# A change to a kernel

A Trainium2 kernel in Tile. Each change is traced through the code before it is run; then its result is given, and at the end why.

## The inputs

From the reference program:

~~~python
D_MODEL = 1024
BATCH = 1
SEQ = 256
DEPTH = 1
CHUNK = 64
N_HEADS_A = 4
HEAD_DIM_A = 64
WIDTH_A = N_HEADS_A * 2 * HEAD_DIM_A
Q_BLOCK = 128
N_HEADS_B = 8
HEAD_DIM_B = 64
WIDTH_B = N_HEADS_B * HEAD_DIM_B
N_PREV_CHUNKS = 8
REL_CLIP = 128
IN_COLS = 3 * WIDTH_A + 3 * WIDTH_B + 2 * D_MODEL
N_EXPERTS = 32
TOP_K = 4
D_FF = 1024
SWIGLU_ALPHA = 1.702
SWIGLU_LIMIT = 7.0
EXPERT_BLOCK = 128
DEEPNORM_ALPHA = (2 * DEPTH) ** 0.25
DEEPNORM_BETA = (8 * DEPTH) ** -0.25
LN_EPS = 1e-5
DEPTH_2 = 2
CONV_DIM = D_MODEL // 2
CONV_WIDTH = 3
HG_HEADS = 4
HG_DK = 128
HG_DV = (D_MODEL // 2) // HG_HEADS
HG_FDIM = HG_HEADS * HG_DK
HG_WIDTH = HG_HEADS * HG_DV
SB_HEADS = 16
SB_HEAD_DIM = D_MODEL // SB_HEADS
SB_WIDTH = SB_HEADS * SB_HEAD_DIM
D_FF_2 = 4 * D_MODEL
N_EVEN = (DEPTH_2 + 1) // 2
N_ODD = DEPTH_2 // 2
AB_IN = 3 * CONV_DIM + 2 * HG_FDIM + 2 * HG_WIDTH
AB_MIX = CONV_DIM + HG_WIDTH
EPS = 1e-6
_drawn_inputs = setup_inputs
def setup_inputs(seed=0):
    out = dict(first_inputs(seed))
    for name, value in second_inputs(seed + 1).items():
        if name != "x":
            out[name + "_2"] = value
    return out
def setup_inputs(seed=0):
    import zlib
    import numpy as np
    out = dict(_drawn_inputs(seed))
    spreads = {}
    factors = {'b_gate': 8.0,
     'lambda_q1': 24.707,
     'lambda_k1': 3.845,
     'lambda_q2': 4.682,
     'lambda_k2': 6.963,
     'subln_w': 5.234,
     'rel_bias': 8.0,
     'w_branch_b': 2.9,
     'b_router': 8.0,
     'b_exp_in': 8.0,
     'b_exp_out': 8.0,
     'norm_mix_2': 4.687,
     'norm_mlp_2': 23.16,
     'hg_norm_2': 64.0,
     'lb_logits_2': 7.597,
     'q_norm_2': 200.0,
     'k_norm_2': 200.0,
     'w_qkv_2': 8.0,
     'w_out_c_2': 8.0}
    for name, (base, spread) in spreads.items():
        noise = np.random.default_rng([zlib.crc32(name.encode()), seed]).standard_normal(out[name].shape)
        drawn = base * np.exp(spread * noise) if base else spread * noise
        out[name] = __import__('jax').numpy.asarray(drawn.astype(out[name].dtype))
    for name, factor in factors.items():
        out[name] = (out[name] * factor).astype(out[name].dtype)
    return out
~~~

## The kernel

This version passes the check below. Parts that the changes do not touch are left out, as marked.

~~~python
import math
from contextlib import ExitStack
import concourse.bass as bass
import concourse.tile as tile
from concourse import mybir
from concourse.bass import ds
from concourse._compat import with_exitstack
F32 = mybir.dt.float32
F32R = mybir.dt.float32r
I32 = mybir.dt.int32
U32 = mybir.dt.uint32
AF = mybir.ActivationFunctionType
ALU = mybir.AluOpType
AX = mybir.AxisListType
ET = mybir.EngineType
NE = 32
# ... lines 17 to 44 left out
class Spare:
    def __init__(self, first, second):
        self.first, self.second = first, second
    def __getitem__(self, key):
        _, r, c = key
        if r == 0:
            return self.first[:, c]
        q = c.start // 1024
        return self.second[q][:, c.start - 1024 * q:c.stop - 1024 * q]
# ... lines 54 to 60 left out
):
    nc = tc.nc
    V, S, G, T = nc.vector, nc.scalar, nc.gpsimd, nc.tensor
    PSUM = bass.MemoryType.PSUM
    const = ctx.enter_context(tc.tile_pool(name="const", bufs=1))
    act = ctx.enter_context(tc.tile_pool(name="act", bufs=1))
    ring = ctx.enter_context(tc.tile_pool(name="ring", bufs=3))
    wsp = ctx.enter_context(tc.tile_pool(name="wsp", bufs=2))
    t2 = ctx.enter_context(tc.tile_pool(name="t2", bufs=8))
    accp = ctx.enter_context(tc.tile_pool(name="accp", bufs=5))
# ... lines 71 to 73 left out
    def bank(name="bank", tag="b"):
        return pp.tile([128, 512], F32, tag=tag, name=name)
    def tmp(name, n=512, dt=F32):
        return t2.tile([128, 512], dt, tag="t", name=name)[:, :n]
# ... lines 78 to 81 left out
    def rows_of(src, n, w=128):
        return bass.AP(tensor=src.tensor, offset=src.offset, ap=[[w, n], [1, w]])
    mark = {}
    fill = Fill()
    p1 = None
    keep = tc.keep_in_program_order
    x_tm = act.tile([128, 2, 1024], F32, name="x_tm")
# ... lines 89 to 91 left out
    facc = bcs
    jp = tmp("jp", 256, I32)
    keep(G.iota(jp, pattern=[[1, 256]], base=0, channel_multiplier=-1))
    ident = const.tile([128, 128], F32, name="ident")
# ... lines 96 to 98 left out
    def wload(src, shape_str, pool=None, parts=1, pin=False, **kw):
        s = (pool or ring).tile([128, 4096], F32, tag="w", name="w")
        n = 1
        for d in src.shape[1:]:
            n *= d
        view = s[:, 0:n].rearrange(shape_str, **kw)
        k = src.shape[1] // parts
        for i in range(parts):
            ins = nc.sync.dma_start(view[:, i * k:(i + 1) * k], src[:, i * k:(i + 1) * k])
            mark["SP"] = ins.ins
            if pin:
                keep(ins)
        return view
# ... lines 112 to 123 left out
    for src, r0, n in ((ln1_g, 16, 8), (ln1_b, 24, 8), (norm_mix_2, 32, 16),
                       (norm_mlp_2, 48, 16), (c_2, 64, 8), (conv_w_2, 72, 12), (hg_norm_2, 84, 4),
                       (lb_logits_2, 88, 12), (subln_w, 100, 1)):
# ... lines 127 to 139 left out
    def rsqrt(dst, src, eps, scale=1.0):
        n = dst.shape[1]
        v, y, u = small("rsq_v", n), small("rsq_y", n), small("rsq_u", n)
        V.tensor_scalar(v, src, scale, eps, op0=ALU.mult, op1=ALU.add)
        V.tensor_scalar(u.bitcast(I32), v.bitcast(I32), 1, None, op0=ALU.arith_shift_right)
# ... lines 145 to 149 left out
    def rsqrt_g(dst, src, eps, scale=1.0):
        n = dst.shape[1]
        v = small("rsq_v", n)
        V.tensor_scalar(v, src, scale, eps, op0=ALU.mult, op1=ALU.add)
# ... lines 154 to 161 left out
        mark["V"] = V.tensor_tensor(lo, src, hi.bitcast(F32), op=ALU.subtract).ins
# ... lines 163 to 165 left out
    def fm(src, evac, name, c0=0, n=8, tag="b"):
        for c in range(c0, c0 + n, 2):
# ... lines 168 to 171 left out
            last = evac(c, p)
# ... lines 173 to 175 left out
    def evac_affine(xh, xl, g, b, keep=None):
        def f(c, p):
            v = tmp("aff") if keep is None else two(keep, c)
            S.activation(v[:, 0:256], p[:, 0:256], AF.Identity, bias=b[:, c:c + 1], scale=g[:, c:c + 1])
            V.tensor_scalar(v[:, 256:512], p[:, 256:512], g[:, c + 1:c + 2], b[:, c + 1:c + 2],
                            op0=ALU.mult, op1=ALU.add)
            if xh is not None:
                return split(two(xh, c), two(xl, c), v)
        return f
    hold, ready, deferred = [], [], []
    def wsplit(ws, k, n0):
# ... lines 187 to 189 left out
        wl = wsp.tile([128, 2, 512], F32R, tag="wl", name="wl")
# ... lines 191 to 195 left out
    def gemm_a(xh, xl, wk, outs, first=True, last=True):
        n = len(wk)
        for i in range(0, n, 2):
            ws, k, n0, _ = wk[i]
            wh, wl = wsplit(ws, k, n0)
# ... lines 201 to 214 left out
    def gemm_b(xh, xl, ws, n0, outs):
        for k in range(0, 8, 2):
            wh, wl = wsplit(ws, k, n0)
            for j in range(2):
                z = k + j == 7
                for m in range(4):
# ... lines 221 to 226 left out
                    last = T.matmul(o, ls, xh[:, k + j, :], start=False, stop=z and m % 2 == 1, skip_group_check=True)
            fill.tick()
        return last.ins
    def whole(ws, n0=0, ks=range(8)):
        return [(ws, k, n0, k) for k in ks]
    def gemm_wide(ah, al, tiles, outs, side=iter(()), done=lambda n, t: None, cut=False):
        for i, (ws, c) in enumerate(tiles):
# ... lines 234 to 242 left out
    def gemm_tail(ah, al, ws, c, outs, first=False, done=lambda n, t: None, cut=True):
        for n in range(2):
# ... lines 245 to 247 left out
            wh, wl = wsplit(ws, 2, 512 * n)
# ... lines 249 to 266 left out
    ring2 = st2.enter_context(tc.tile_pool(name="ring2", bufs=4, reuse_waits="tile"))
    ring3 = st2.enter_context(tc.tile_pool(name="ring3", bufs=1, reuse_waits="tile"))
# ... lines 269 to 303 left out
    slot_i = const.tile([128, 64], F32, name="slot_i")
    G.iota(slot_i, pattern=[[1, 64]], base=0, channel_multiplier=0, allow_small_or_imprecise_dtypes=True)
# ... lines 306 to 356 left out
        V.tensor_reduce(le, lp, axis=AX.X, op=ALU.add)
# ... lines 358 to 380 left out
    def chain_a():
        ss = [small("ss", 4) for _ in range(2)]
        units = [(t, h) for t in range(2) for h in range(4)]
        held = {}
# ... lines 385 to 397 left out
        def second(u):
# ... lines 399 to 403 left out
            aT = tmp("aT", 256)
            S.copy(aT[:, :128 * (t + 1)], p[:, :128 * (t + 1)])
            held[u] = s, aT
        def third(u):
            t, h = u
            s, aT = held.pop(u)
            o = bank("oa")
            for kt in range(t + 1):
                T.matmul(o[:, 0:128], aT[:, kt * 128:(kt + 1) * 128], vA[:, kt, h * 128:(h + 1) * 128],
# ... lines 413 to 415 left out
        def fin(t):
# ... lines 417 to 419 left out
            V.tensor_tensor(o3, o3, r4[:, :, None].to_broadcast([128, 4, 128]), op=ALU.mult)
            p = bank("oaT")
            for h in range(4):
                T.transpose(p[:, h * 128:(h + 1) * 128], oA[:, t, h * 128:(h + 1) * 128], ident)
            v = tmp("oaS")
# ... lines 425 to 440 left out
    def chain_b():
        pT, held = {}, {}
        def first(j, t):
            nk, ps = scores(2, j, t)
            s = tmp("sB").rearrange("p (c k) -> p c k", c=2)
# ... lines 446 to 450 left out
            held[j, t] = s
        def second(j, t):
            s = held.pop((j, t))
            nk = 128 * (t + 1)
            if t == 0:
                pT[j] = [tmp("pT").rearrange("p (a q) -> p a q", a=2) for _ in range(2)]
            p = bank("bT")
            for c in range(2):
                for kt in range(t + 1):
                    T.transpose(p[:, c * 256 + kt * 128:c * 256 + (kt + 1) * 128],
                                s[:, c, kt * 128:(kt + 1) * 128], ident)
            for c in range(2):
                S.copy(pT[j][c][:, 0:t + 1, t * 128:(t + 1) * 128],
# ... lines 464 to 486 left out
    V.tensor_reduce(qsel, ident[:, 0:128:32], axis=AX.X, op=ALU.add)
# ... lines 488 to 493 left out
    def ada(items, late=True):
        def finish(l, j, acc, tag):
            v, hf = divmod(j, 2)
            p = bank("ada", tag)
            c = 8 * v + 4 * hf
            for q in range(4):
                T.matmul(p[:, q:q + 1], acc[:, q * 128:(q + 1) * 128], qsel, start=q == 0, stop=q == 3,
                         skip_group_check=True)
            V.tensor_tensor(modT[l][:, c:c + 4], p[:, 0:4], abT[:, 48 * l + c:48 * l + c + 4], op=ALU.add)
            if v in (1, 4) and hf:
# ... lines 504 to 506 left out
        def flush(h):
            if h[1] // 2 in (2, 5):
                pending.append(h)
            else:
                finish(*h)
        def load(l, j, i, pin=False):
            w = ada_ring[0](i)
            r = 128 * ada_ring[2]
            ins = nc.gpsimd.dma_start(w, ada_w_2[l, r * i:r * (i + 1), 512 * j:512 * (j + 1)]
                                      .rearrange("(k p) n -> p k n", p=128))
            if pin:
                keep(ins)
            return w
        held, got = [], None
        for n, (l, j, tag) in enumerate(items):
            if len(held) > 2:
                flush(held.pop(0))
            if late and n == len(items) - 1:
                while held:
                    flush(held.pop(0))
                yield
            if got is None:
                got = [load(l, j, i, True) for i in range(2)]
                yield
            kp = ada_ring[2]
            nxt = []
            pa = bank("adp", tag)
            for i in range(8 // kp):
                for r in range(kp):
                    k = kp * i + r
                    q = 32 * (k % 4)
                    T.matmul(pa[q:q + 32, :], silu_c[:, k:k + 1].to_broadcast([128, 32]), got[i][:, r, :],
                             start=k < 4, stop=k >= 4, skip_group_check=True)
                if i + 2 < 8 // kp:
                    got.append(load(l, j, i + 2))
                elif ada_ring[1] and n + 1 < len(items):
                    nxt.append(load(*items[n + 1][0:2], i + 2 - 8 // kp))
            acc = accp.tile([128, 512], F32, tag="a", name="adacc")
            S.copy(acc, pa)
            got = nxt or None
            held.append((l, j, acc, tag))
            yield
        for h in held:
            flush(h)
    late_rows = []
    def finish_rows(last=False):
        if last:
            late_rows.extend(gate_row(*h) for h in drain(iter(())))
        while late_rows:
            late_rows.pop(0)()
    def gate_cols(j):
        return gate[:, j // 6, 512 * (j % 2):512 * (j % 2) + 512]
    def gate_row(l, j, acc, tag):
        p = bank("ada", tag)
        g = gate_cols(j)
        keep(T.matmul(p, qsel.to_broadcast([128, 128]), acc, start=True, stop=True))
        return lambda: V.tensor_tensor(g, g, p, op=ALU.add)
    def drain_into(side):
        for _ in side:
            pass
    def drain(side):
        drain_into(side)
        taken = list(pending)
# ... lines 570 to 574 left out
    V.tensor_scalar(silu_c, silu_c, 1.0, None, op0=ALU.add)
# ... lines 576 to 586 left out
    _, kb_end = qk_block(w_kb, 3)
    with tc.issue_after(kb_end):
        for b, r in ((bias_b0, rtoe[:, 0:5, ::-1]), (bias_b1, rtoe[:, 5:8, ::-1])):
            S.copy(b, r)
# ... lines 591 to 596 left out
    rr = const.tile([128, 2, 32], F32, name="rr")
    gw = const.tile([128, 2, 32], F32, name="gw")
# ... lines 599 to 604 left out
    for k in range(8):
        T.matmul(pb[:, 0:32], vT[:, 24 + k:25 + k].to_broadcast([128, 128]), wr[:, k, :], start=k == 0, stop=k == 7)
    V.tensor_tensor(brt, brt, pb[:, 0:32], op=ALU.add)
    V.tensor_tensor(wr, wr, vT[:, 16:24, None].to_broadcast([128, 8, 32]), op=ALU.mult)
# ... lines 609 to 625 left out
    o = [banks("ba") for _ in range(2)]
# ... lines 627 to 630 left out
    o = [banks("bb") for _ in range(2)]
    gemm_wide(ohl[:, 1, 0], ohl[:, 1, 1], [(wb, 0)], o)
    next(ada0)
    for n in range(2):
        for t in range(2):
            m = tmp("mB")
# ... lines 637 to 641 left out
    wo = [wcols(w_out[0], 0, 1024, k0=4 * i, kc=4, pool=ring, pin=True) for i in range(2)]
    spread(ln1_g, ln1_b)
    o = [banks("wo") for _ in range(2)]
    def join(n, t):
        V.scalar_tensor_tensor(x_tm[:, t, 512 * n:512 * (n + 1)], x_tm[:, t, 512 * n:512 * (n + 1)], ALPHA, o[n][t],
                               op0=ALU.mult, op1=ALU.add)
    gemm_wide(xh, xl, [(wo[0], 0), (wo[1], 4)], o, done=join)
    lg = small("lg", 64).rearrange("p (t e) -> p t e", t=2)
    m8 = small("m8", 16).rearrange("p (t k) -> p t k", t=2)
    i8 = const.tile([128, 2, 8], U32, name="i8")
    f8 = small("f8", 16).rearrange("p (t k) -> p t k", t=2)
    Mr = const.tile([128, 2, 32], F32R, name="M")
    M = Mr.bitcast(F32)
    uor = tmp("uor", 256, F32R)
    ur, onr = uor[:, 0:128], uor[:, 128:256]
    V.tensor_copy(ur, u_lt)
    V.tensor_copy(onr, ones)
# ... lines 659 to 670 stand in the diff
    rs = small("ln1r", 2)
    for t in range(2):
        stats(x_tm[:, t], t, mv, "ln1")
        rsqrt_g(rs[:, t:t + 1], mv[:, t, 1:2], 1e-5)
        normed = V.tensor_scalar(x_tm[:, t], x_tm[:, t], mv[:, t, 0:1], rs[:, t:t + 1], op0=ALU.subtract, op1=ALU.mult).ins
    first_bias(0, 0)
    for t in range(2):
        for hf in range(2):
            p = bank("h1T")
            for c in range(4):
                keep(T.transpose(p[:, c * 128:(c + 1) * 128], x_tm[:, t, (4 * hf + c) * 128:(4 * hf + c + 1) * 128],
                                 ident))
            if hf:
                S.copy(h1T[2 * t + 1], p)
            else:
                V.tensor_copy(h1T[2 * t], p)
        if t == 0:
            with tc.issue_after(normed):
                V.tensor_tensor(h1[:, 0], x_tm[:, 0], bcs[:, 0], op=ALU.mult)
        for k in range(8):
            keep(T.matmul(pl[:, 32 * t:32 * t + 32], h1T[2 * t + k // 4][:, (k % 4) * 128:(k % 4 + 1) * 128], wr[:, k, :], start=k == 0,
# ... lines 692 to 696 left out
        V.tensor_scalar(Mr[:, t], slot_i[:, 0:32], f8[:, t, 0:1], None, op0=ALU.is_equal)
        for j in range(1, 4):
            V.scalar_tensor_tensor(Mr[:, t], slot_i[:, 0:32], f8[:, t, j:j + 1], M[:, t],
                                   op0=ALU.is_equal, op1=ALU.add)
    with tc.issue_after(mark["G"]):
        G.tensor_tensor(h1[:, 1], x_tm[:, 1], bcs[:, 0], op=ALU.mult)
        for t in (1, 0):
            G.tensor_tensor(h1[:, t], h1[:, t], bcs[:, 1], op=ALU.add)
    first_bias(0, 1)
    first_bias(1, 0)
    pr = bank("rank")
    keep(T.matmul(pr[:, 0:64], ur, Mr.rearrange("p t e -> p (t e)"), start=True, stop=False, skip_group_check=True))
    keep(T.matmul(pr[:, 32:64], onr, Mr[:, 0], start=False, stop=False, skip_group_check=True))
    keep(T.matmul(pr[:, 64:96], onr, Mr[:, 0], start=False, stop=False, skip_group_check=True))
    keep(T.matmul(pr[:, 64:96], onr, Mr[:, 1], start=False, stop=True, skip_group_check=True))
    V.scalar_tensor_tensor(rr, pr[:, 0:64].rearrange("p (t e) -> p t e", t=2), 1.0, M, op0=ALU.add, op1=ALU.mult)
    V.tensor_scalar(rr, rr, -1.0, None, op0=ALU.add)
    first_bias(1, 1)
    V.tensor_copy(cnt, pr[:, 64:96])
    st1.close()
    bo = []
    def load_bo():
        for n in range(2):
# ... lines 720 to 757 stand in the diff
        sel = tmp("sel", 256).rearrange("p (t s) -> p t s", t=2)
        for t in range(2):
            for a in range(n):
# ... lines 761 to 767 stand in the diff
                for t in range(2):
# ... lines 769 to 848 stand in the diff
    eg = small("eg", 64).rearrange("p (t e) -> p t e", t=2)
    gs = small("gs", 2)
    for t in range(2):
        S.activation(eg[:, t], lg[:, t], AF.Exp, bias=nm[:, t:t + 1])
        V.scalar_tensor_tensor(eg[:, t], eg[:, t], 1.0, M[:, t], op0=ALU.mult, op1=ALU.mult,
                               accum_out=gs[:, t:t + 1])
    gr = small("gr", 2)
    V.reciprocal(gr, gs)
    for t in range(2):
        V.tensor_scalar(gw[:, t], eg[:, t], gr[:, t:t + 1], None, op0=ALU.mult)
    def facc_init():
        next(ada0, None)
        with tc.issue_after(first_sel):
            for t in range(2):
                V.tensor_scalar(facc[:, t], h1[:, t], ALPHA, None, op0=ALU.mult)
    def ln2_rows():
        for i, v in enumerate((ln2_g, ln2_b)):
            for n in range(2):
                row = tmp("row")[0:1]
# ... lines 868 to 870 left out
                S.copy(x_tm[:, i, 512 * n:512 * (n + 1)], p)
    def out_bias():
        pg = bank("gT")
        for t in range(2):
            T.transpose(pg[0:32, t * 128:(t + 1) * 128], gw[:, t], ident)
        gT = tmp("gTs", 256)
        V.tensor_copy(gT[0:32], pg[0:32, 0:256])
        for t in range(2):
            for n in range(2):
                p = bank("fi")
                T.matmul(p, gT[0:32, t * 128:(t + 1) * 128], bo[n], start=True, stop=True)
                f = facc[:, t, n * 512:(n + 1) * 512]
# ... lines 883 to 892 left out
    def later_consts():
        G.iota(row_f, pattern=[[1, 1]], base=0, channel_multiplier=1, allow_small_or_imprecise_dtypes=True)
        nb = small("nb", 32)
        V.tensor_scalar(nb, cnt, float(CAP), None, op0=ALU.is_gt)
# ... lines 897 to 901 left out
        V.tensor_tensor(pre, cum, nb, op=ALU.subtract)
        ia = tmp("ia").rearrange("p (j e) -> p j e", j=16)
        ib = tmp("ib").rearrange("p (j e) -> p j e", j=16)
        jb = slot_i[:, 0:16, None].to_broadcast([128, 16, 32])
        V.tensor_tensor(ia, jb, pre[:, None, :].to_broadcast([128, 16, 32]), op=ALU.is_ge)
        V.tensor_tensor(ib, jb, cum[:, None, :].to_broadcast([128, 16, 32]), op=ALU.is_lt)
        V.tensor_tensor(ia, ia, ib, op=ALU.mult)
        V.tensor_tensor(ib, ia, slot_i[:, None, 0:32].to_broadcast([128, 16, 32]), op=ALU.mult)
        V.tensor_reduce(tab[:, 0], ib, axis=AX.X, op=ALU.add)
        V.tensor_tensor(ib, ia, pre[:, None, :].to_broadcast([128, 16, 32]), op=ALU.mult)
        V.tensor_reduce(tab[:, 1], ib, axis=AX.X, op=ALU.add)
        V.tensor_tensor(tab[:, 1], slot_i[:, 0:16], tab[:, 1], op=ALU.subtract)
# ... lines 914 to 916 left out
        jp2 = tmp("jp2", 128, I32)
        G.iota(jp2, pattern=[[1, 128]], base=0, channel_multiplier=-1)
        V.tensor_scalar(u_gt, jp2, 0.0, None, op0=ALU.is_lt)
        V.tensor_scalar(zmask, jp2, 0.0, NEG, op0=ALU.is_le, op1=ALU.mult)
        col = tmp("col", 128, I32)
# ... lines 922 to 924 left out
        for i, sh in enumerate((4, 3, 2, 1, 0)):
            ci, ri = tmp("ci", 128, I32), small("ri", 1).bitcast(I32)
# ... lines 927 to 930 left out
            V.tensor_scalar(masks[:, i, :], ci, rf, None, op0=ALU.is_equal)
        for i in range(4):
            V.tensor_tensor(masks[:, i, :], masks[:, i, :], masks[:, i + 1, :], op=ALU.subtract)
            V.tensor_tensor(masks[:, i, :], masks[:, i, :], u_lt, op=ALU.mult)
        lb = small("lb", 12).rearrange("p (a c) -> p a c", a=3)
        lmx = small("lmx", 4)
        lt = vT[:, 88:100].rearrange("p (a c) -> p a c", a=3)
        V.tensor_tensor(lmx, lt[:, 0], lt[:, 1], op=ALU.max)
        V.tensor_tensor(lmx, lmx, lt[:, 2], op=ALU.max)
        V.tensor_tensor(lb, lt, lmx[:, None, :].to_broadcast([128, 3, 4]), op=ALU.subtract)
        S.activation(lb, lb, AF.Exp)
        lsum = small("lsum", 4)
        V.tensor_tensor(lsum, lb[:, 0], lb[:, 1], op=ALU.add)
        V.tensor_tensor(lsum, lsum, lb[:, 2], op=ALU.add)
# ... lines 945 to 989 stand in the diff
        eo = nc.values_load(ti[0:1, ds(it, 1)], engines=(ET.SP,), min_val=0, max_val=NE - 1)
        cur = small("cur", 2)
        V.tensor_copy(cur, tab[:, :, ds(it, 1)].rearrange("p a o -> p (a o)"))
        oh = small("oh", 32)
        V.tensor_scalar(oh, slot_i[:, 0:32], cur[:, 0:1], None, op0=ALU.is_equal)
        e4, ohc = small("e4", 4), small("ohc", 4)
        V.tensor_scalar(e4[:, 0:1], cur[:, 0:1], 4.0, None, op0=ALU.mult)
        V.tensor_scalar(e4, slot_i[:, 0:4], e4[:, 0:1], None, op0=ALU.add)
        V.tensor_scalar(ohc, e4, row_f, None, op0=ALU.is_equal)
        sel2 = small("sel2", 64).rearrange("p (t e) -> p t e", t=2)
        rk, gk = small("rk", 2), small("gk", 2)
        for src, dst in ((rr, rk), (gw, gk)):
# ... lines 1002 to 1011 stand in the diff
    st3 = ExitStack()
    p3 = st3.enter_context(tc.tile_pool(name="p3", bufs=1, reuse_waits="tile"))
    xhl = p3.tile([128, 2, 8, 256], F32R, name="xhl3")
    xh, xl = xhl[:, 0], xhl[:, 1]
    def norm_fm(l, i, ws, side, tag="b", rtag="g", order=((0, 0), (0, 1), (1, 0), (1, 1)),
                early=False):
        ss = small("nss", 6).rearrange("p (t n) -> p t n", t=2)
        rs, v = small("nrs", 2), small("nv", 2)
        ps = [bank("nT", tag) for _ in range(4)]
        pb, rb = bank("rb", rtag), tmp("rb", 256)
        sp = [[wsp.tile([128, 2, 512], F32R, tag=w, name=w) for w in ("wh", "wl")] for _ in range(2)]
        ready.extend(sp)
        gates = drain(iter(()))
        rows = []
        if early:
            for q in range(2):
                keep(S.copy(sp[q][0], ws[:, 2 * q:2 * q + 2, 0:512]))
            rows.append(gate_row(*gates.pop(0)))
        for n, t in order:
            if (n, t) == order[2] and not early:
                keep(S.copy(sp[0][0], ws[:, 0:2, 0:512]))
            for cs in pieces(n, t, not early):
                cols = slice(n * 512 + cs.start, n * 512 + cs.stop)
                q = n + (cs.start > 0)
                keep(S.activation(h1[:, t, cols], xr[:, t, cols], AF.Square, scale=1.0 / 32.0,
                                  accum_out=ss[:, t, q:q + 1]))
        if not early:
            keep(S.copy(sp[1][0], ws[:, 2:4, 0:512]))
        for n, t in order:
            for c in range(4 * n, 4 * n + 4):
                keep(T.transpose(ps[c // 2][:, (c % 2) * 256 + t * 128:(c % 2) * 256 + (t + 1) * 128],
                                 xr[:, t, c * 128:(c + 1) * 128], ident))
        for t in range(2):
# ... lines 1045 to 1047 left out
            last = G.tensor_tensor(rs[:, t:t + 1], v[:, t:t + 1], mhalf, op=ALU.pow)
            half = slice(128 * t, 128 * (t + 1))
            keep(T.matmul(pb[:, half], rs[:, t:t + 1].to_broadcast([128, 128]), ident, start=t == 0, stop=t == 1,
                          skip_group_check=True))
        S.copy(rb, pb[:, 0:256])
        for g in gates:
            rows.append(gate_row(*g))
        with tc.issue_after(nv.ins):
            V.tensor_tensor(sp[0][1], ws[:, 0:2, 0:512], sp[0][0].bitcast(F32), op=ALU.subtract)
        with tc.issue_after(last.ins):
            last = G.tensor_tensor(sp[1][1], ws[:, 2:4, 0:512], sp[1][0].bitcast(F32), op=ALU.subtract)
        with tc.issue_after(last.ins):
            for l_, i_ in {(0, 0): ((0, 0), (0, 1)), (0, 1): ((1, 0),), (1, 0): ((1, 1),)}.get((l, i), ()):
# ... lines 1061 to 1066 left out
        for c in range(8):
            w = tmp("aff", 256)
# ... lines 1069 to 1073 left out
        late_rows.extend(rows)
    def resid(o, t, n, i, store=False):
        for cs in pieces(n, t):
            cols = slice(512 * n + cs.start, 512 * n + cs.stop)
            y = tmp("res")[:, 0:cs.stop - cs.start]
            V.tensor_tensor(y, o[:, cs], gate[:, i, cols], op=ALU.mult)
            xa = xr[:, t, cols]
            mark["x"] = V.tensor_tensor(xa, xa, y, op=ALU.add).ins
            if store:
                nc.sync.dma_start(out[0, t * 128:(t + 1) * 128, cols], xa)
    def mlp(l, last, w_first, items, then=lambda side: None):
        with tc.tile_pool(name="pm", bufs=2, reuse_waits="tile") as pm, tc.tile_pool(name="ram", bufs=2, reuse_waits="tile") as ram:
            ada_ring[:] = ada_pool(ram)
            acc = [[bank("acc") for _ in range(2)] for _ in range(2)]
            def up(f):
# ... lines 1089 to 1094 left out
                for m in range(2):
                    hv = tmp("hv")
                    S.activation(hv, o[m], AF.Relu)
                    V.tensor_tensor(hv, hv, hv, op=ALU.mult)
                    split(two(hh[:, 0], 2 * m), two(hh[:, 1], 2 * m), hv)
# ... lines 1100 to 1102 left out
            hh = up(0)
            for f in range(8):
                nh = up(f + 1) if f < 7 else None
# ... lines 1106 to 1108 left out
                if f == 7:
                    gemm_tail(hh[:, 0], hh[:, 1], w2, 0, acc, done=lambda n, t: resid(acc[n][t], t, n, 1, last))
                else:
                    for n in range(2):
                        gemm_a(hh[:, 0], hh[:, 1], whole(w2, 512 * n, range(4)), acc[n], first=f == 0, last=False)
# ... lines 1114 to 1127 left out
    def centre(t):
        for n in range(2):
            cols = slice(512 * n, 512 * (n + 1))
            V.scalar_tensor_tensor(xr[:, t, cols], sums[t, n], mv[:, t, 0:1], x_tm[:, 0, cols], op0=ALU.subtract,
                                   op1=ALU.mult)
    for t in range(2):
        st_ = small("ln2st", 12).rearrange("p (a k) -> p a k", a=2)
        for n in range(2):
            V.bn_stats(st_[:, n, :], sums[t, n])
        V.bn_aggr(mv[:, t, :], st_)
    rsqrt_g(rs, mv[:, :, 1], 1e-5)
    for t in range(2):
        centre(t)
        for n in range(2):
            cols = slice(512 * n, 512 * (n + 1))
            V.scalar_tensor_tensor(xr[:, t, cols], xr[:, t, cols], rs[:, t:t + 1], x_tm[:, 1, cols], op0=ALU.mult,
# ... lines 1144 to 1148 left out
    o = banks("hf")
# ... lines 1150 to 1155 left out
    keep(S.preload_act_table_set("natural_log_exp_and_others"))
# ... lines 1157 to 1166 left out
    for m in range(2):
        S.copy(two(hq, 2 * m), o[m])
# ... lines 1169 to 1178 left out
    def chain_h():
        G.memset(AT, 0.0)
        V.tensor_tensor(hE[:, :, 0:128], hb[:, :, 0:128], hb[:, :, 127:128].to_broadcast([128, 4, 128]),
# ... lines 1182 to 1189 left out
        S.copy(A01, p.rearrange("p (h t) -> p h t", h=4))
        yield
        for sz in (128, 64, 32, 16, 8, 4, 2):
            hs = sz // 2
            bv, E, M_, q_, k_ = [flat(a).rearrange("p (n s) -> p n s", s=sz) for a in (hb, hE, hM, hq, hk)]
            V.tensor_tensor(E, bv, bv[:, :, hs - 1:hs].to_broadcast([128, 1024 // sz, sz]), op=ALU.subtract)
# ... lines 1196 to 1206 left out
            if sz >= 32:
                for b in range(0, 128, sz):
                    lo_ = slice(b, b + hs)
                    S.copy(A8[lo_, :, b + hs:b + sz], p[lo_, :, b // 2:b // 2 + hs])
            else:
                i = {16: 0, 8: 1, 4: 2, 2: 3}[sz]
                n = 128 // sz
                V.copy_predicated(A8.rearrange("p a (n s) -> p a n s", s=sz)[:, :, :, hs:],
                                  upper(masks[:, i, :], sz)[:, None].to_broadcast([128, 8, n, hs]),
                                  p.rearrange("p a (n s) -> p a n s", s=hs))
            yield
        for t in range(2):
            p = pairs(t, hk, hq)
            V.copy_predicated(AT[:, t], masks[:, 4:5, :].to_broadcast([128, 4, 128]), p)
        yield
    def chain_out():
        s8, r8 = small("s8", 8), small("r8", 8)
        ybs = []
        for t in range(2):
# ... lines 1226 to 1232 left out
            sq = tmp("sq")
# ... lines 1234 to 1237 left out
            ybs.append(yb)
        yield
        rsqrt(r8, s8, 1e-6, 1.0 / 128.0)
        for t in range(2):
            yb = ybs[t].rearrange("p (h d) -> p h d", h=4)
            V.tensor_tensor(yb, yb, r8[:, 4 * t:4 * t + 4, None].to_broadcast([128, 4, 128]), op=ALU.mult)
        yield
        for t in range(2):
            p = bank("ybT")
            for h in range(4):
                T.transpose(p[:, h * 128:(h + 1) * 128], ybs[t][:, h * 128:(h + 1) * 128], ident)
# ... lines 1249 to 1255 left out
    def hg_cols(c0, name, w=None, wide=False):
        w = wcols(w_in_ab_2[0], c0, 512) if w is None else w
# ... lines 1258 to 1296 left out
        V.tensor_tensor(cvs[m], cvs[m], o[m], op=ALU.mult)
        split(two(yh, 2 * m), two(yl, 2 * m), cvs[m])
    def proj_out(l, ah, al, w, order, side):
        tiles = [(wcols(w, 0, 1024, k0=4 * i, kc=4), 4 * i) for i in order]
# ... lines 1301 to 1346 left out
    def chain_s(hf):
# ... lines 1348 to 1364 left out
        held = {}
        def first(c):
            Z = zp.tile([128, 2, 384], F32, tag="Z", name="Z")
# ... lines 1368 to 1400 left out
        def third(c):
            Z, _ = held.pop(c)
# ... lines 1403 to 1446 left out
def kernel(**inputs):
# ... lines 1448 to 1454 left out
    for name in _INS:
        a = _np.ascontiguousarray(inputs[name])
        arrays[f"in_{name}_dram"] = a
        args.append(nc.dram_tensor(f"in_{name}_dram", a.shape, _mybir.dt.from_np(a.dtype), kind="ExternalInput").ap())
    for i, (shape, dtype) in enumerate(_OUTS):
        dt = _mybir.dt.from_np(_np.dtype(dtype))
        args.append(nc.dram_tensor(f"out_{i}_dram", shape, dt, kind="ExternalOutput").ap())
# ... lines 1462 to 1465 left out
~~~

## The check

Each version is built for the chip and then run in the instruction-level simulator with its race detector on. The run must end, and the outputs must be finite and agree with the reference within bounds. A version can fail by a data race, a semaphore race, a deadlock, NaN or inf, wrong values, a read of memory that it has not written, or a refusal by the build. The simulator fills memory that was never written with NaN and refuses most reads of bytes that still belong to an earlier tile. Tile gives a tile its slot at its first write; tiles of one tag take their slots in the order in which the code first writes them, while other ready work may be reordered; a deadlock over slots is found when the kernel is built.

## Change 1, to the kernel above

~~~diff
--- before.py
+++ after.py
@@ -659,12 +659,15 @@
     bi = accp.tile([128, 512], F32, tag="a", name="bi")
     keep(nc.sync.dma_start(bi, b_exp_in[0].rearrange("e (q n) -> (e q) n", q=4)))
     first_acc = [(bank("pg", "g"), bank("pu", "g")) for _ in range(2)]
-    def expert_bias(p, oh, q, pin=lambda i: i, halves=(0, 1)):
+    def bias_sel(oh):
+        return oh
+    def expert_bias(p, oh, half, pin=lambda i: i, halves=(0, 1)):
         for hv in halves:
-            pin(T.matmul(p[64 * hv:64 * hv + 64, :], oh[:, q + hv:q + hv + 1].to_broadcast([128, 64]), bi,
+            q = 2 * half + hv
+            pin(T.matmul(p[64 * hv:64 * hv + 64, :], oh[:, q:q + 1].to_broadcast([128, 64]), bi,
                          start=True, stop=False))
-    def first_bias(e, i, halves=(0, 1)):
-        expert_bias(first_acc[e][i], ident[:, 4 * e:4 * e + 4], 2 * i, keep, halves)
+    def first_bias(e, i):
+        expert_bias(first_acc[e][i], ident[:, 4 * e:4 * e + 4], i, keep)
     pl = bank("lg")
     h1T = [tmp("h1T") for _ in range(4)]
     mv = small("ln1mv", 4).rearrange("p (t k) -> p t k", t=2)
@@ -720,38 +723,38 @@
             bo.append(accp.tile([128, 512], F32, tag="a", name="bo")[0:32])
             nc.gpsimd.dma_start(bo[n], b_exp_out[0, :, 512 * n:512 * (n + 1)])
     n_tile = [0]
-    def w_exp(e, only2=False):
-        wi = w_exp_in[0, e] if isinstance(e, int) else w_exp_in[0, ds(e, 1)].rearrange("o k n -> (o k) n")
-        wo_ = w_exp_out[0, e] if isinstance(e, int) else w_exp_out[0, ds(e, 1)].rearrange("o k n -> (o k) n")
-        def pick():
-            if only2:
-                return ring3
-            m = n_tile[0]
-            n_tile[0] += 1
-            return ((ring2, ring, ring2, ring2, ring, ring3, ring, ring2) if m < 16 else
-                    (ring2, ring, ring2, ring2, ring, ring2, ring3, ring))[m % 8]
-        def tin(i):
-            return wload(wi[i * 256:(i + 1) * 256, :].rearrange("(p r) n -> p r n", r=2), "p (r n) -> p r n", r=2,
-                         pool=pick(), pin=not only2 and n_tile[0] <= 8,
-                         parts=2 if isinstance(e, int) and e == NE - 1 and i > 1 else 1)
-        def tout(i):
-            return wload(wo_[i * 512:(i + 1) * 512, :].rearrange("(p r) n -> p r n", r=4), "p (r n) -> p r n", r=4,
-                         pool=pick(), pin=not only2 and n_tile[0] <= 8,
-                         parts=4 if isinstance(e, int) and e == NE - 1 and i == 1 else 1)
-        def spare():
-            src = wi[512:768, :].rearrange("(p r) n -> p r n", r=2)
-            a = x_tm.rearrange("p t n -> p (t n)")
-            b = [wsp.tile([128, 1024], F32, tag="wl", name="ws") for _ in range(2)]
-            keep(nc.sync.dma_start(a, src[:, 0]))
-            for q in range(2):
-                keep(nc.sync.dma_start(b[q], src[:, 1, 1024 * q:1024 * (q + 1)]))
-            return Spare(a, b)
-        if isinstance(e, int) and e == 1:
-            return [lambda: tin(0), lambda: tin(1), spare, lambda: tin(3)] + [lambda i=i: tout(i) for i in range(2)]
-        return [lambda i=i: tin(i) for i in range(4)] + [lambda i=i: tout(i) for i in range(2)]
-    def w_all(ld):
-        w = [f() for f in ld]
-        return w[0:4], w[4:6]
+    def pick():
+        m = n_tile[0]
+        n_tile[0] += 1
+        return (ring2, ring, ring3, ring2, ring, ring2, ring, ring2)[m % 8]
+    def rows_in(e):
+        return w_exp_in[0, e] if isinstance(e, int) else w_exp_in[0, ds(e, 1)].rearrange("o k n -> (o k) n")
+    def rows_out(e):
+        return w_exp_out[0, e] if isinstance(e, int) else w_exp_out[0, ds(e, 1)].rearrange("o k n -> (o k) n")
+    def tin(e, i, pool=None, pin=True):
+        return wload(rows_in(e)[i * 256:(i + 1) * 256, :].rearrange("(p r) n -> p r n", r=2), "p (r n) -> p r n", r=2,
+                     pool=pool or pick(), pin=pin, parts=2 if isinstance(e, int) and e == NE - 1 and i > 1 else 1)
+    def tout(e, i, pool=None, pin=True):
+        return wload(rows_out(e)[i * 512:(i + 1) * 512, :].rearrange("(p r) n -> p r n", r=4), "p (r n) -> p r n", r=4,
+                     pool=pool or pick(), pin=pin, parts=4 if isinstance(e, int) and e == NE - 1 and i == 1 else 1)
+    def spare():
+        src = w_exp_in[0, 1][512:768, :].rearrange("(p r) n -> p r n", r=2)
+        a = x_tm.rearrange("p t n -> p (t n)")
+        b = [wsp.tile([128, 1024], F32, tag="wl", name="ws") for _ in range(2)]
+        keep(nc.sync.dma_start(a, src[:, 0]))
+        for q in range(2):
+            keep(nc.sync.dma_start(b[q], src[:, 1, 1024 * q:1024 * (q + 1)]))
+        return Spare(a, b)
+    def step_tiles(e):
+        out = [("in", e, 0), ("in", e, 1)] if e < NE else []
+        out += [("out", e - 1, i) for i in range(2)] if e else []
+        return out + ([("in", e, 2), ("in", e, 3)] if e < NE else [])
+    loaded = {}
+    def get(key):
+        if key not in loaded:
+            kind, e, i = key
+            loaded[key] = spare() if key == ("in", 1, 2) else (tin if kind == "in" else tout)(e, i)
+        return loaded[key]
     def gather(rank_aps, pin=lambda i: i):
         n = len(rank_aps)
         xg = wsp.tile([128, 8, 128], F32, tag="wh", name="xg")
@@ -761,7 +764,7 @@
                 mark["sel"] = V.tensor_scalar(sel[:, t, a * 64:(a + 1) * 64], slot_i, rank_aps[a][:, t:t + 1], None,
                                               op0=ALU.is_equal).ins
         w = 64 * n
-        for hf in range(2):
+        def half(hf):
             p = bank("xg")
             for kc in range(4):
                 i, r = divmod(4 * hf + kc, 2)
@@ -769,80 +772,72 @@
                     pin(T.matmul(p[:, kc * 128:kc * 128 + w], h1[:, t, 256 * i + r:256 * (i + 1):2], sel[:, t, 0:w],
                                  start=t == 0, stop=t == 1))
             S.copy(xg[:, 4 * hf:4 * hf + 4, 0:w], p.rearrange("p (k s) -> p k s", k=4)[:, :, 0:w])
-        return xg
-    def spread_sel(rank_ap, gate_ap):
-        sd = tmp("sd", 256).rearrange("p (t s) -> p t s", t=2)
-        for t in range(2):
-            for d_ in range(2):
-                V.tensor_scalar(sd[:, t, d_ * 64:(d_ + 1) * 64], slot_i, rank_ap[:, t:t + 1], gate_ap[:, t:t + 1],
-                                op0=ALU.is_equal, op1=ALU.mult)
-        p2_ = bank("sT")
-        for t in range(2):
-            T.transpose(p2_[:, t * 128:(t + 1) * 128], sd[:, t], ident)
-        sT = tmp("sTs", 256)
-        S.copy(sT, p2_[:, 0:256])
-        return sT
-    def expert(xg, a, sel_, oh, tin, tout, mid=None, acc=None, sums=None, ahead=None):
-        sT = sel_()
-        pg_, pu_ = acc or (bank("pg", "g"), bank("pu", "g"))
-        if acc is None:
-            expert_bias(pg_, oh, 0)
-            expert_bias(pu_, oh, 2)
-        for i in range(4):
-            for r, p, b0 in ((0, pg_, 0), (0, pu_, 1024), (1, pg_, 0), (1, pu_, 1024)) if i < 3 else (
-                    (0, pg_, 0), (1, pg_, 0), (0, pu_, 1024), (1, pu_, 1024)):
-                for hv in range(2):
-                    up = T.matmul(p[64 * hv:64 * hv + 64, :], xg[:, 2 * i + r, a * 64:(a + 1) * 64],
-                                  tin[i][:, r, b0 + hv * 512:b0 + (hv + 1) * 512], start=False, stop=i == 3 and r == 1)
-            if i == 0:
-                mark["up"] = up.ins
-        last = up.ins
-        mark["ups"] = last
-        if mid:
-            mid()
-        def take_sum(t, after):
-            if sums is not None:
-                with tc.issue_after(after):
-                    for j in range(2):
-                        p = bank("pc", "bg"[t])
-                        T.matmul(p, ident, facc[:, t, j * 512:(j + 1) * 512], start=True, stop=False)
-                        sums[t, j] = p
-        take_sum(0, last)
+        return xg, half
+    def spread_sel(rank_ap, gate_ap, pin=lambda i: i, held=tmp):
+        sd = held("sd")[:, 0:256].rearrange("p (t s) -> p t s", t=2)
+        for t in range(2):
+            V.tensor_scalar(sd[:, t].rearrange("p (d s) -> p d s", d=2), slot_i[:, None, :].to_broadcast([128, 2, 64]),
+                            rank_ap[:, t:t + 1], gate_ap[:, t:t + 1], op0=ALU.is_equal, op1=ALU.mult)
+        def turn():
+            p2_ = bank("sT")
+            for t in range(2):
+                pin(T.transpose(p2_[:, t * 128:(t + 1) * 128], sd[:, t], ident))
+            sT = tmp("sTs", 256)
+            S.copy(sT, p2_[:, 0:256])
+            return sT
+        return turn
+    def up_tile(acc, xg, a, i, w, pin=lambda i: i):
+        pg_, pu_ = acc
+        for r, p, b0 in ((0, pg_, 0), (0, pu_, 1024), (1, pg_, 0), (1, pu_, 1024)) if i < 3 else (
+                (0, pg_, 0), (1, pg_, 0), (0, pu_, 1024), (1, pu_, 1024)):
+            for hv in range(2):
+                last = pin(T.matmul(p[64 * hv:64 * hv + 64, :], xg[:, 2 * i + r, a * 64:(a + 1) * 64],
+                                    w[:, r, b0 + hv * 512:b0 + (hv + 1) * 512], start=False, stop=i == 3 and r == 1))
+        mark["up"] = last.ins
+    def aside(name):
+        return accp.tile([128, 512], F32, tag="a", name=name)
+    def swiglu(acc, held=tmp):
+        pg_, pu_ = acc
         gc = tmp("gc")
         V.tensor_scalar(gc, pg_, 7.0, None, op0=ALU.min)
         sg = tmp("sg")
         S.activation(sg, gc, AF.Sigmoid, scale=1.702)
         V.tensor_tensor(sg, sg, gc, op=ALU.mult)
-        uc = tmp("uc")
+        uc = held("uc")
         V.tensor_scalar(uc, pu_, -7.0, 7.0, op0=ALU.max, op1=ALU.min)
         V.scalar_tensor_tensor(uc, uc, 1.0, sg, op0=ALU.add, op1=ALU.mult)
-        if ahead:
-            ahead()
+        return uc
+    def down_turn(uc, pin=lambda i: i):
         p = bank("aT")
         for r in range(4):
-            last = T.transpose(p[:, r * 128:(r + 1) * 128], uc[:, r:512:4], ident)
-        take_sum(1, last.ins)
+            last = pin(T.transpose(p[:, r * 128:(r + 1) * 128], uc[:, r:512:4], ident))
+        mark["aT"] = last.ins
         aT = tmp("aTs")
         S.copy(aT, p)
-        py = bank("py")
-        for i in range(2):
-            for r in range(4):
-                for j in range(2):
-                    T.matmul(py[64 * j:64 * j + 64, :], aT[:, r * 128 + i * 64:r * 128 + (i + 1) * 64],
-                             tout[i][:, r, j * 512:(j + 1) * 512], start=i == 0 and r == 0, stop=i == 1 and r == 3)
+        return aT
+    def down_tile(py, aT, i, w, pin=lambda i: i):
+        for r in range(4):
+            for j in range(2):
+                pin(T.matmul(py[64 * j:64 * j + 64, :], aT[:, r * 128 + i * 64:r * 128 + (i + 1) * 64],
+                             w[:, r, j * 512:(j + 1) * 512], start=i == 0 and r == 0, stop=i == 1 and r == 3))
+    def evict(py):
         ys = tmp("ys")
         S.copy(ys, py)
+        return ys
+    def combine(sT, ys, sums=None, pin=lambda i: i):
         for t in range(2):
             pc = []
             for j in range(2):
                 p = sums[t, j] if sums else bank("pc")
-                T.matmul(p, sT[64 * j:64 * j + 64, t * 128:(t + 1) * 128], ys[64 * j:64 * j + 64, :],
-                         start=not sums, stop=True)
+                pin(T.matmul(p, sT[64 * j:64 * j + 64, t * 128:(t + 1) * 128], ys[64 * j:64 * j + 64, :],
+                             start=not sums, stop=True))
                 pc.append(p)
             for j in range(0 if sums else 2):
                 f = facc[:, t, j * 512:(j + 1) * 512]
                 V.tensor_tensor(f, f, pc[j], op=ALU.add)
-    xg = gather([rr[:, :, 0]], keep)
+    xg0, half0 = gather([rr[:, :, 0]], keep)
+    for hf in range(2):
+        half0(hf)
     first_sel = mark["sel"]
     nm = small("nmx", 2)
     V.tensor_scalar(nm, m8[:, :, 0], -1.0, None, op0=ALU.mult)
@@ -945,45 +940,68 @@
         V.reciprocal(lsum, lsum)
         V.tensor_tensor(lbl[:, 0], lb[:, 0], lsum, op=ALU.mult)
         V.tensor_scalar(lbl[:, 1], lbl[:, 0], -1.0, 1.0, op0=ALU.mult, op1=ALU.add)
-    sums, xg1 = {}, []
-    def after_first():
-        with tc.issue_after(mark["up"]):
-            xg1.append(gather([rr[:, :, 1]]))
-        facc_init()
-    last_acc, last_sel = [], []
-    def before_last():
-        ee = NE - 1
-        with tc.issue_after(mark["ups"]):
-            last_acc.extend([bank("pg", "g"), bank("pu", "g")])
+    sums, xgs, downs = {}, {0: (xg0, 0)}, {}
+    def take_sum(t):
+        for j in range(2):
+            p = bank("pc", "bg"[t])
+            keep(T.matmul(p, ident, facc[:, t, j * 512:(j + 1) * 512], start=True, stop=False))
+            sums[t, j] = p
+    def step(e):
+        w = {key: get(key) for key in step_tiles(e)}
+        d = downs.pop(e - 1, None)
+        nxt = None
+        if e < NE:
+            acc = first_acc[e] if e < 2 else (bank("pg", "g"), bank("pu", "g"))
+            if e > 1:
+                eb = bias_sel(ident[:, 4 * e:4 * e + 4])
+                expert_bias(acc[0], eb, 0, keep)
+                expert_bias(acc[1], eb, 1, keep)
+            xg, a = xgs.pop(e)
+            up_tile(acc, xg, a, 0, w["in", e, 0], keep)
+            if e == 0:
+                with tc.issue_after(mark["up"]):
+                    xg_, nxt = gather([rr[:, :, 1]], keep)
+                xgs[1] = xg_, 0
+            elif e % 2 and e + 1 < NE:
+                with tc.issue_after(mark["up"]):
+                    xg_, nxt = gather([rr[:, :, e + 1 + b] for b in range(2)], keep)
+                xgs[e + 1], xgs[e + 2] = (xg_, 0), (xg_, 1)
+        if nxt:
+            nxt(0)
+        if d:
+            uc, turn = d
+            aT = down_turn(uc, keep)
+        if e < NE:
+            up_tile(acc, xg, a, 1, w["in", e, 1], keep)
+        else:
+            take_sum(1)
+        if d:
+            sT = turn()
+            py = bank("py")
             for i in range(2):
-                expert_bias(last_acc[i], ident[:, 4 * ee:4 * ee + 4], 2 * i)
-            last_sel.append(spread_sel(rr[:, :, ee], gw[:, :, ee]))
-    def pairs_of(e0, e1, xg, got=()):
-        got = list(got)
-        for e in range(e0, e1, 2):
-            nxt = None
-            for a in range(2):
-                ee = e + a
-                w = got[0:6]
-                got = got[6:]
-                w = w + [f() for f in w_exp(ee)[len(w):]]
-                tin, tout = w[0:4], w[4:6]
-                if ee == 1:
-                    xg = xg1.pop()
-                mid = {0: after_first, 2: load_bo, 4: ln2_rows, 6: out_bias}.get(ee)
-                acc = first_acc[ee] if ee < 2 else last_acc if ee == NE - 1 else None
-                expert(xg, a if e else 0, last_sel.pop if ee == NE - 1 else lambda: spread_sel(rr[:, :, ee], gw[:, :, ee]),
-                       ident[:, 4 * ee:4 * ee + 4], tin, tout, mid, acc, sums if ee == NE - 1 else None,
-                       before_last if ee == NE - 2 else None)
-                if a == 0 and e + 2 < NE:
-                    with tc.issue_after(mark["up"]):
-                        nxt = gather([rr[:, :, e + 2 + b] for b in range(2)])
-            xg = nxt
-            if e == 0:
-                later_consts()
-        return xg
-    xg = pairs_of(0, 20, xg)
-    got = [f() for f in w_exp(20) + w_exp(21)[0:1]]
+                down_tile(py, aT, i, w["out", e - 1, i], keep)
+            ys = evict(py)
+        if e < NE:
+            up_tile(acc, xg, a, 2, w["in", e, 2], keep)
+        if nxt:
+            nxt(1)
+        if d:
+            combine(sT, ys, sums if e == NE else None, keep)
+        if e < NE:
+            up_tile(acc, xg, a, 3, w["in", e, 3], keep)
+            if e == NE - 1:
+                take_sum(0)
+            held = aside if e == 20 else tmp
+            downs[e] = swiglu(acc, held), spread_sel(rr[:, :, e], gw[:, :, e], keep, held)
+    for e in range(21):
+        step(e)
+        if e == 0:
+            facc_init()
+            later_consts()
+        elif e in (2, 4, 6):
+            {2: load_bo, 4: ln2_rows, 6: out_bias}[e]()
+    for key in step_tiles(21) + step_tiles(22)[0:1]:
+        get(key)
     with tc.issue_after(mark["SP"]):
         n_over = nc.values_load(ti[0:1, 16:17], min_val=0, max_val=15)
     with tc.For_i(0, n_over, 1) as it:
@@ -1002,10 +1020,23 @@
             V.tensor_tensor(sel2, src, oh[:, None, :].to_broadcast([128, 2, 32]), op=ALU.mult)
             V.tensor_reduce(dst, sel2, axis=AX.X, op=ALU.add)
         V.tensor_scalar(rk, rk, cur[:, 1:2], None, op0=ALU.subtract)
-        xo = gather([rk])
-        tin, tout = w_all(w_exp(eo, only2=True))
-        expert(xo, 0, lambda: spread_sel(rk, gk), ohc, tin, tout)
-    pairs_of(20, NE, xg, got)
+        xo, half = gather([rk])
+        half(0)
+        half(1)
+        acc = (bank("pg", "g"), bank("pu", "g"))
+        eb = bias_sel(ohc)
+        expert_bias(acc[0], eb, 0)
+        expert_bias(acc[1], eb, 1)
+        for i in range(4):
+            up_tile(acc, xo, 0, i, tin(eo, i, ring3, False))
+        turn = spread_sel(rk, gk)
+        aT = down_turn(swiglu(acc))
+        py = bank("py")
+        for i in range(2):
+            down_tile(py, aT, i, tout(eo, i, ring3, False))
+        combine(turn(), evict(py))
+    for e in range(21, NE + 1):
+        step(e)
     w_ahead = [wcols(w_in_ab_2[0], 2048, 512), wcols(w_in_ab_2[0], 1536, 512), wcols(w_in_ab_2[0], 2560, 512)]
     st2.close()
     xr = facc
~~~

### Trace

1. Hunks in order.
- Hunk 1: adds the identity `bias_sel`; `expert_bias` takes `half` and forms `q = 2 * half + hv`. Touches `bi`, `first_acc` (PSUM tag "g").
- Hunk 2: `w_exp` becomes `pick`, `tin`, `tout`, `spare`, `step_tiles`, `get`; a new pool pattern over ring2 (4 slots), ring (3), ring3 (1); every static load pinned.
- Hunk 3: the gather's `hf` loop becomes `half(hf)`.
- Hunk 4: `expert` is cut into pieces; `spread_sel` writes both halves in one instruction; `aside` draws from accp tag "a" (5 slots).
- Hunk 5: `step(e)` pipelines up(e) with down(e-1), TensorE work pinned by `keep`; prefetch of `step_tiles(21) + step_tiles(22)[0:1]`.
- Hunk 6: the `For_i` body is rebuilt on ring3; steps 21 to 32 follow.

2. Bias columns. `first_bias(e, i)` passes half=i, so q = 2i+hv, as `2 * i` plus hv gave before. Half 0 gives columns 0,1 and half 1 gives 2,3 of the four-wide `oh`. The indices agree, for `ohc` too.

3. Load order and `pick` index m. Step 0 loads in(0,0..3) at m=0..3. Step 1 loads in(1,0), in(1,1), out(0,0), out(0,1) at m=4..7, then spare, then in(1,3) at m=8. Step e≥2 starts at m = 9+6(e-2): step 2 at 9, step 20 at 117, step 21 at 123..128, and in(22,0) at 129.
Each period of eight holds ring2 four times, ring three times and ring3 once, so tile m takes the slot of tile m-8. TensorE consumes tiles in the order in0, in1, out0, out1, in2, in3, which is the order of `step_tiles`. From m=8 on, a step's load therefore waits on a reader that stands earlier in the pinned TensorE order. No cycle forms here.

4. Are all eight slots held when the loop needs ring3? The prefetch holds m=123..129, m%8 = 3,4,5,6,7,0,1: ring2, ring, ring2, ring, ring2, ring2, ring. That is ring2 four times and ring three times, exactly the pool sizes. Index 2, ring3, is absent; its last tile is m=122, in(20,3), read by `up_tile(acc, xg, a, 3, ...)` in step 20. The body's `tin(eo, i, ring3, False)` finds the slot free. In the body each ring3 tile is read by its `up_tile` or `down_tile` before the next is needed, and out(0) depends only on up 3 finishing.

5. The spare. `spare` takes two wsp "wl" tiles, both slots, and overwrites `x_tm`. Pinned on SP at position after m=7. Tiles m=0..7 fill the eight slots, so the spare loads wait only on the readers of `x_tm` (the `h1` products and transposes), which precede step 0. m=8 waits on up(0,0). `ln2_rows` rewrites `x_tm` after step 4, past up(1,2). Does `keep` order across engines matter? The spare DMA is traced at the top of step 1, and its wait is on instructions traced far earlier, so the answer does not change the finding.

6. Gather slots, wsp tag "wh", 2 slots. xg0 takes one, xg for expert 1 (step 0) the other. Step 1 gathers experts 2,3: `nxt(0)` copies into a new tile, needing xg0 released, whose last reader up(0,3) is in step 0. Step 3 gathers 4,5 while the tile for 2,3 is live and expert 1's is released. Step 19 gathers 20,21, which stays live across the loop; the body's `xo` takes the second slot, freed by up(19,3). Step 21 gathers 22,23. Step 29 gathers 30,31; at e=31 `e + 1 < NE` is false. `xgs.pop(e)` is filled for every e to 31. `nxt(1)` completes columns 4..7 within the gathering step, ahead of their first read a step later.

7. Tag "g" banks. `first_acc` allocates four at once, so at least four exist; the pool lines are left out. Step e allocates two while acc(e-1) awaits `swiglu`, which runs on VectorE and ScalarE after up(e-1,3). `take_sum(0)` takes two "b" banks at the end of step 31 and `take_sum(1)` two "g" banks in step 32. Can step 32 run on the remaining "b" banks? It uses aT, sT and py in turn, each freed by a ScalarE copy, and `combine` with `sums` allocates none. In ordinary steps `combine` holds two "pc" while "xg" is evacuated by an independent copy. The adds `f + pc[j]` follow both matmuls, needing two banks, as `pc` did before.

8. Are the sums complete when seeded? `take_sum(0)` reads `facc[:, 0]` after `combine` of expert 30 in step 31; `take_sum(1)` comes later still. Both use `start=True`, one group per bank, and the final `combine` uses `start=not sums`, False, so expert 31 is added on. `facc_init` is traced after step 0, before the first `combine` in step 1. `out_bias` after step 6 adds into `facc`, and addition order is free.

9. Tag "t", 8 slots. Entering step e: uc(e-1), sd(e-1) live, gc and sg released when uc is done. Then sel (live until `nxt(1)`), aTs, sTs, ys: six at most. Then gc, sg, uc, sd of expert e arrive; uc(e-1) and sd(e-1) are released by the transposes, aTs by down, sTs and ys by `combine`, all before up(e,3) in TensorE order. After step 0, `later_consts` adds ia, ib, jp2, col, ci beside uc(0), sd(0): two held plus short-lived ones whose readers are VectorE work traced there. Whether a left-out line keeps a "t" tile live through this phase is not printed. If slots are handed out from a free pool, eight suffice.

10. Tiles crossing the loop. At e=20 `held = aside`, so uc and sd are accp tiles. accp then holds `bi`, uc, sd; the two `bo` are released by `out_bias`, and `adacc` tiles enter through the `ada0` generator. Three of five are accounted for; how many `adacc` remain pending is set in left-out lines. acc(20) is consumed by `swiglu` before the loop, so no PSUM bank crosses it. In the body `turn()` and `evict(py)` evaluate in argument order; sd, gc, sg, uc, aTs, sTs, ys, sel total eight, and sel is released early.

11. The new `tensor_scalar` in `spread_sel`. The output `sd[:, t]` as [128,2,64] is contiguous; the input is `slot_i` with step 0 on d, fp32, SBUF; both pointer scalars are fp32 [128,1]. The Trainium skill, "DVE: scalar operands, raw-bit mode, write accounting and state across instructions", requires two pointer scalars to share a dtype, and `rr` and `gw` are both F32. All 256 columns are written before the transposes read them. `gw` is written above the first `step`. Row tiles 0 and 64 in `combine` write separate banks `pc[0]`, `pc[1]`.

12. `issue_after(mark["up"])` now covers only the VectorE `sel` writes; the matmuls are traced later through `nxt`. It adds edges only on TensorE, so nothing is lost but a hint. `first_sel` is read right after the first gather.

13. Weighing. No printed line yields wrong values or an unwritten read. The riskiest new access is the loop body's ring3 load beside seven prefetched tiles, closed by the pattern in `pick` leaving index 2 out of m=123..129. The residual risk is a slot cycle under the pinned order in accp or "t", which rests on unprinted counts. The version should pass.

Verdict before the run: it passes the check (chance of passing: 66 in 100).

### Result

The version passed the check. It also gave the right result on a Trainium2 chip.

## Why change 1 passed

A near version deadlocked:

~~~text
DeadlockException: Deadlock detected!
Tile sel_4874 (needed by I-4834, BassTileLoopBlock from kernel.py::1004) is waiting for a slot of tag 't' of pool 't2' (bufs=8); only 2 of that tag's slots are held (by sd_4803, uc_4800), but this control-flow block can't start until as many are free as its body uses.
If the tiles on a line above must be live at the same time, raise bufs= for their tag or give some of them another tag.
  line 1490, in kernel: with _tile.TileContext(nc) as tc:
~~~

From that version to this one:

~~~diff
--- before.py
+++ after.py
@@ -774,6 +774,6 @@
             S.copy(xg[:, 4 * hf:4 * hf + 4, 0:w], p.rearrange("p (k s) -> p k s", k=4)[:, :, 0:w])
         return xg, half
-    def spread_sel(rank_ap, gate_ap, pin=lambda i: i):
-        sd = tmp("sd", 256).rearrange("p (t s) -> p t s", t=2)
+    def spread_sel(rank_ap, gate_ap, pin=lambda i: i, held=tmp):
+        sd = held("sd")[:, 0:256].rearrange("p (t s) -> p t s", t=2)
         for t in range(2):
             V.tensor_scalar(sd[:, t].rearrange("p (d s) -> p d s", d=2), slot_i[:, None, :].to_broadcast([128, 2, 64]),
@@ -795,5 +795,7 @@
                                     w[:, r, b0 + hv * 512:b0 + (hv + 1) * 512], start=False, stop=i == 3 and r == 1))
         mark["up"] = last.ins
-    def swiglu(acc):
+    def aside(name):
+        return accp.tile([128, 512], F32, tag="a", name=name)
+    def swiglu(acc, held=tmp):
         pg_, pu_ = acc
         gc = tmp("gc")
@@ -802,5 +804,5 @@
         S.activation(sg, gc, AF.Sigmoid, scale=1.702)
         V.tensor_tensor(sg, sg, gc, op=ALU.mult)
-        uc = tmp("uc")
+        uc = held("uc")
         V.tensor_scalar(uc, pu_, -7.0, 7.0, op0=ALU.max, op1=ALU.min)
         V.scalar_tensor_tensor(uc, uc, 1.0, sg, op0=ALU.add, op1=ALU.mult)
@@ -990,5 +992,6 @@
             if e == NE - 1:
                 take_sum(0)
-            downs[e] = swiglu(acc), spread_sel(rr[:, :, e], gw[:, :, e], keep)
+            held = aside if e == 20 else tmp
+            downs[e] = swiglu(acc, held), spread_sel(rr[:, :, e], gw[:, :, e], keep, held)
     for e in range(21):
         step(e)
~~~

The tight place is the entry to `tc.For_i(0, n_over, 1)`. The pipelined `step(e)` leaves expert 20's `uc` and `sd` in `downs[20]`. They are written before the loop and last read in step 21, after it.

The deciding rule comes from the message, not from a skill page: as it puts it for tag `t`, this control-flow block can't start until as many of that tag's slots are free as its body uses. The printed body draws eight tiles of tag "t": `sel`, `sd`, `gc`, `sg`, `uc`, `aTs`, `sTs`, `ys`. Pool `t2` has `bufs=8`.

In the near version `swiglu` and `spread_sel` always used `tmp`. So `sd_4803` and `uc_4800` held two slots and left six free. The block, which needs `sel_4874`, waited for more free slots, while the two holders could be released only after the block. The builder's own count for the body is not printed; it is above six, likely eight.

`held = aside if e == 20 else tmp` moves these two tiles to tag "a" of `accp` (five slots), beside `bi`. No printed "t" tile then crosses the loop. The kernel before the change needed no such line, since `expert` finished expert 19 before the loop.

The single ring3 slot is also free at entry: the prefetch takes m=123..129, remainders 3,4,5,6,7,0,1, and skips index 2.

The trace in hindsight. Step 10 decided it: `uc` and `sd` cross the loop as `accp` tiles, and the body draws eight "t" tiles. It never stated the block-entry rule that joins these facts, and step 13 ranked ring3 as the riskiest access.

Step 5 is false in "wait only on the readers of `x_tm`": the two `b` loads also need both "wl" slots released by earlier `wsplit` tiles. This causes no fault. The counts of steps 3, 4 and 9 recount correctly.

Steps 7, 9 and 10 rested on left-out lines: the bank pool sizes, other live "t" tiles, pending `adacc` tiles. The pass settles these doubts: no slot cycle formed.

To carry over. When a change pipelines work so that tiles written before a `For_i` are read after it, list those tiles by tag. Check that `bufs` minus the tiles held across the loop still covers what the loop body draws from that tag.
